# A change to a kernel

A Trainium2 kernel in Tile. Each change is traced through the code before it is run; then its result is given, and at the end why.

## The inputs

From the reference program:

~~~python
D_MODEL = 1024
BATCH = 1
SEQ = 1024
DEPTH = 1
DN_HEADS = 8
DN_DK = 128
DN_DV = 128
DN_CONV = 4
DN_CHUNK = 64
DIL_GROUPS = ((128, 1), (512, 4), (2048, 16))
DIL_HEADS = 4
DIL_DH = 128
ATT_BLOCK = 128
NORM_EPS = 1e-6
N_DIL = len(DIL_GROUPS)
DN_QK_W = DN_HEADS * DN_DK
DN_V_W = DN_HEADS * DN_DV
DIL_W = DIL_HEADS * DIL_DH
PROJ_SIZES = (DN_QK_W, DN_QK_W, DN_V_W, DN_V_W, DN_HEADS, DN_HEADS,
              N_DIL * DIL_W, N_DIL * DIL_W, N_DIL * DIL_W, DIL_W, D_MODEL, D_MODEL)
PROJ_W = sum(PROJ_SIZES)
kernel_name = "hybrid_deltanet_dilated_alibi_block"
_drawn_inputs = setup_inputs
def setup_inputs(seed: int = 0) -> dict:
    key = jax.random.key(seed)
    ks = jax.random.split(key, 12)
    f32 = jnp.float32
    x = jax.random.normal(ks[0], (BATCH, SEQ, D_MODEL), f32)
    norm_w = 1.0 + 0.01 * jax.random.normal(ks[1], (DEPTH, D_MODEL), f32)
    w_in = jax.random.normal(ks[2], (DEPTH, D_MODEL, PROJ_W), f32) * D_MODEL ** -0.5
    conv_w = jax.random.normal(ks[3], (DEPTH, DN_CONV, 2 * DN_QK_W + DN_V_W), f32) * DN_CONV ** -0.5
    a_log = jnp.log(jax.random.uniform(ks[4], (DEPTH, DN_HEADS), f32, 1.0, 16.0))
    dt = jnp.exp(jax.random.uniform(ks[5], (DEPTH, DN_HEADS), f32, np.log(1e-3), np.log(1e-1)))
    dt_bias = dt + jnp.log(-jnp.expm1(-dt))
    dn_norm_w = 1.0 + 0.01 * jax.random.normal(ks[6], (DEPTH, DN_DV), f32)
    w_o_dn = jax.random.normal(ks[7], (DEPTH, DN_V_W, D_MODEL), f32) * DN_V_W ** -0.5
    w_o_dil = jax.random.normal(ks[8], (DEPTH, DIL_W, D_MODEL), f32) * DIL_W ** -0.5
    w_out = jax.random.normal(ks[9], (DEPTH, D_MODEL, D_MODEL), f32) * D_MODEL ** -0.5
    final_norm_w = 1.0 + 0.01 * jax.random.normal(ks[10], (D_MODEL,), f32)
    return {"x": x, "norm_w": norm_w, "w_in": w_in, "conv_w": conv_w, "a_log": a_log,
            "dt_bias": dt_bias, "dn_norm_w": dn_norm_w, "w_o_dn": w_o_dn, "w_o_dil": w_o_dil,
            "w_out": w_out, "final_norm_w": final_norm_w}
def setup_inputs(seed=0):
    import zlib
    import numpy as np
    out = dict(_drawn_inputs(seed))
    spreads = {}
    factors = {'norm_w': 8.0, 'dn_norm_w': 8.0, 'final_norm_w': 5.84}
    for name, (base, spread) in spreads.items():
        noise = np.random.default_rng([zlib.crc32(name.encode()), seed]).standard_normal(out[name].shape)
        drawn = base * np.exp(spread * noise) if base else spread * noise
        out[name] = __import__('jax').numpy.asarray(drawn.astype(out[name].dtype))
    for name, factor in factors.items():
        out[name] = (out[name] * factor).astype(out[name].dtype)
    return out
~~~

## The kernel

This version passes the check below. Parts that the changes do not touch are left out, as marked.

~~~python
import math
from contextlib import ExitStack, contextmanager, nullcontext
import concourse.bass as bass
import concourse.tile as tile
from concourse import mybir
from concourse._compat import with_exitstack
from concourse.masks import make_identity
F32 = mybir.dt.float32
F32R = mybir.dt.float32r
AF = mybir.ActivationFunctionType
OP = mybir.AluOpType
PSUM = bass.MemoryType.PSUM
DRAM = bass.MemoryType.DRAM
S = 1024
D = 1024
EPS = 1e-6
NEG = 1e30
OFF = {"qa": 0, "ka": 1024, "va": 2048, "za": 3072, "ba": 4096, "qb": 4112, "kb": 5648,
       "vb": 7184, "zb": 8720, "ga": 9232, "gb": 10256}
PW = 11280
NH = 8
DIL = ((128, 1), (512, 4), (2048, 16))
AH = 4
AOPS = ("A11", "A12", "A22", "S1", "S2", "S3", "S4")
@with_exitstack
def hybrid_block(ctx: ExitStack, tc: tile.TileContext, x, norm_w, w_in, conv_w, a_log, dt_bias,
                 dn_norm_w, w_o_dn, w_o_dil, w_out, final_norm_w, out):
    nc = tc.nc
    V, A, G, T = nc.vector, nc.scalar, nc.gpsimd, nc.tensor
    consts = ctx.enter_context(tc.tile_pool(name="consts", bufs=1))
    aop_pool = ctx.enter_context(tc.tile_pool(name="aops", bufs=1))
    wp = ctx.enter_context(tc.tile_pool(name="wp", bufs=2))
    dp = ctx.enter_context(tc.tile_pool(name="dp", bufs=5))
    ps = ctx.enter_context(tc.tile_pool(name="ps", bufs=1, space=PSUM))
    dr = ctx.enter_context(tc.tile_pool(name="dr", bufs=1, space=DRAM))
    def pst(tag, bufs=1):
        return ps.tile([128, 512], F32, name="p_" + tag, tag=tag, bufs=bufs)
    def bc(ap, shape):
        return ap.to_broadcast(shape)
    pro = ExitStack()
    hp = pro.enter_context(tc.tile_pool(name="hp", bufs=1))
    def idv(p):
        return p
    def d4():
        return dp.tile([128, 1028], F32, name="d4", tag="d4")
    marks = {}
    @contextmanager
    def band(level):
        saved = tc.cur_priority
        tc.cur_priority = marks.get(level, level * 1000000)
        yield
        marks[level] = tc.cur_priority
        tc.cur_priority = saved
    @contextmanager
    def later(n):
        saved = tc.cur_priority
        tc.cur_priority = saved + n
        yield
        tc.cur_priority = saved
    rows = hp.tile([128, 128], F32, name="rows")
    nwr = hp.tile([1, S], F32, name="nwr")
    xts = []
    def load_x(t):
        xt = aop_pool.tile([128, S], F32, name=f"{('A22', 'S4')[t // 4]}{'HL'[t // 2 % 2]}{t % 2}")
        nc.sync.dma_start(xt, x[0, t * 128:(t + 1) * 128, :])
        xts.append(xt)
    with band(-4):
        V.memset(rows, 0.0)
        for t in range(4):
# ... lines 70 to 72 left out
    ident = consts.tile([128, 128], F32, name="ident")
    neghalf = consts.tile([128, 8], F32, name="neghalf")
    with band(-4):
        make_identity(nc, ident)
        G.memset(neghalf, -0.5)
    ORDER = (("a", "A11", "B11"), ("b", "S2", "T2"), ("a", "A12", "B21"), ("b", "S3", "T3"),
             ("c", "S1", "T1"), ("b", "A22", "T4"), ("c", "S4", "B22"))
    ORDER_LATE = (ORDER[0], ("o", "A12", "B21")) + (ORDER[1],) + ORDER[3:]
    ORDER_LEAD = (ORDER[0], ORDER[2]) + (ORDER[4], ORDER[1], ORDER[3]) + ORDER[5:]
    last_add = [None]
    def gemm_unit(*args, **kw):
        for _ in gemm_steps(*args, **kw):
            pass
    def gemm_steps(ops, raw, nk, dest, after, mid=None, late=False, third=None, ahead=0, lead=None):
        kh = nk // 2
        ko = range(kh)
        b11, b12, b21, b22 = raw(0, 0), raw(1, 0), raw(0, 1), raw(1, 1)
        src = {"B11": b11, "B12": b12, "B21": b21, "B22": b22}
        banks = {}
        seen = dict.fromkeys("abco", 0)
        d = {}
        def add(cb, half, bank):
            dst, vw = d[cb, half]
            last_add[0] = V.tensor_tensor(dst, vw(banks[bank]), dst, OP.add)
        def split(v, first=False):
            eng = G if first else V
            if first:
                wh, wl = (v.rearrange("p (k c) -> p k c", k=4) for v in lead["first"].pop(0))
            else:
                wh = wp.tile([128, 4, 128], F32R, name="wh", tag="wh", bufs=3)
                wl = wp.tile([128, 4, 128], F32R, name="wl", tag="wl", bufs=2)
            A.activation(wh[:, :kh], v, AF.Copy)
            i = eng.tensor_tensor(wl[:, :kh], v, wh[:, :kh].bitcast(F32), OP.subtract)
            if third and seen["b"] == 1:
                with tc.issue_after(i.ins):
                    third()
            return wh, wl
        eng = V if late else G
        t2 = lead["t2"] if lead else wp.tile([128, 4, 128], F32, name="t2", bufs=1)[:, :kh]
        early = [split(b11), split(b21)] if late else []
        def first_sums():
            e = lead["eng"] if lead else eng
            e.tensor_tensor(b12, b22, b12, OP.subtract)
            e.tensor_tensor(t2, b12, b11, OP.add)
            src["T3"], src["T2"] = b12, t2
        if not lead:
            first_sums()
        order = lead["order"] if lead else ORDER_LATE if late else ORDER
        def stationary(p):
            bn = order[p][2]
            if lead and p == 2:
                first_sums()
            if bn == ("T1" if lead else "T3"):
                (lead["eng"] if lead else G).tensor_tensor(b11, b22, t2, OP.subtract)
                G.tensor_tensor(b21, b21, t2, OP.subtract)
                src["T1"], src["T4"] = b11, b21
            return early.pop(0) if early else split(src[bn], lead and lead["first"])
        ready = [stationary(p) for p in range(2 if lead else ahead)]
        if lead:
# ... lines 132 to 134 left out
        for p, (bank, an, bn) in enumerate(order):
            if p + ahead < len(order) and not (lead and p < 2):
                ready.append(stationary(p + ahead))
            wh, wl = ready.pop(0)
            if seen[bank] == 0:
                banks[bank] = pst(lead["bank"][bank] if lead else "o" if bank == "o" else "g" + bank)
            pt = banks[bank]
            new = seen[bank] == 0
# ... lines 143 to 147 left out
            for n, (w, k, m) in enumerate(prods):
                T.matmul(pt, w[:, k], m, start=new and n == 0, stop=n == len(prods) - 1,
                         skip_group_check=not new)
                if ahead and n % 3 == 2 and not (lead and n == len(prods) - 1):
                    yield
            key = (bank, seen[bank])
# ... lines 154 to 156 left out
            elif key == ("b", 1):
                dst, vw = d[1, 0] = dest(1, 0)
                V.tensor_tensor(dst, vw(pt), vw(p1) if vp1 is idv else p1, OP.add)
                if mid:
                    mid()
            elif key == ("o", 1):
                dst, vw = d[0, 0] = dest(0, 0)
                V.tensor_tensor(dst, vw(pt), vw(p1) if vp1 is idv else p1, OP.add)
                after(0, 0)
            elif key == ("a", 2):
                dst, vw = d[0, 0] = dest(0, 0)
                A.activation(dst, vw(pt), AF.Copy)
                after(0, 0)
            elif key == ("b", 2):
                dst, vw = d[1, 1] = dest(1, 1)
                V.tensor_tensor(dst, vw(pt), vw(p1) if vp1 is idv else p1, OP.add)
            if key == (("b", 2) if lead else ("c", 1)):
                add(1, 1, "c")
                after(1, 1)
            elif key == ("b", 3):
                add(0, 1, "b")
                after(0, 1)
            elif key == ("c", 2):
                add(1, 0, "c")
                after(1, 0)
            if lead:
                yield
    weights = [None]
    def raw_tile():
        return wp.tile([128, 4, 128], F32, name="raw", tag="raw", bufs=6)
    def w_raw(w2d, c0, c1, nk, get=raw_tile, which=((0, 0), (1, 1), (1, 0), (0, 1)), tl=None):
        kh = nk // 2
        tl = {} if tl is None else tl
        for i, hf in which:
            tl[i, hf] = get()
            c = (c0, c1)[i]
            weights[0] = nc.sync.dma_start(tl[i, hf][:, :kh], w2d[hf * kh * 128:(hf + 1) * kh * 128, c:c + 128]
                                           .rearrange("(k p) c -> p k c", p=128))
        return lambda cb, hf: tl[cb, hf][:, :kh]
    w2 = w_in[0]
    def powneg(dst, src, n):
        G.tensor_tensor(dst, src, neghalf[:, :n], OP.pow)
    beta = consts.tile([128, NH, 8], F32, name="beta")
    gc = consts.tile([128, NH, 8], F32, name="gc")
    egc = consts.tile([128, NH, 8], F32, name="egc")
    egl = consts.tile([128, NH, 8], F32, name="egl")
    eglc = consts.tile([128, NH, 8], F32, name="eglc")
    gcr_d, egcr_d = (dr.tile([NH, S], F32, name=n) for n in ("gcr_d", "egcr_d"))
    dec_d, decq_d = ([dr.tile([128, 8, 128], F32, name=f"{n}{i}") for i in range(NH)] for n in ("dec", "decq"))
    order = ctx.enter_context(ExitStack())
    order.enter_context(tc.manual_schedule(engines={mybir.EngineType.PE}))
    lead_cols = [OFF["qb"], OFF["kb"]], [OFF["vb"], OFF["qb"] + 512]
    lead_tl = {}, {}
    def hp_raw():
        return hp.tile([128, 4, 128], F32, name="raw1", tag="raw1", bufs=4)
    def lead_raw(u, which):
        return w_raw(w2, *lead_cols[u], 8, (raw_tile, hp_raw)[u], which, lead_tl[u])
    alog_b = consts.tile([128, NH], F32, name="alog_b")
    dtb_b = consts.tile([128, NH], F32, name="dtb_b")
    wba = hp.tile([128, 8, 16], F32, name="wba")
    with band(-4):
        for p in ((0, 0), (0, 1)):
            for u in range(2):
# ... lines 220 to 230 left out
    ones = hp.tile([1, 128], F32, name="ones")
    V.memset(ones, 1.0)
    nwb = [pst("gb"), pst("gc")]
    for i, p in enumerate(nwb):
        T.matmul(p, ones, nwr[:, i * 512:(i + 1) * 512], start=True, stop=True)
    hops = {}
    s1, s2 = ([hp.tile([128, 512], F32, name=f"s{n}{t}") for t in range(4)] for n in "12")
    NAT = {"A11": lambda t: xts[t][:, :512], "A12": lambda t: xts[t][:, 512:], "S1": lambda t: s1[t],
# ... lines 239 to 241 left out
    def normed_rows(t):
        xt = xts[t]
        junk = aop_pool.tile([128, S], F32, name=f"S1{'HL'[t % 2]}0")
        st = hp.tile([128, 2], F32, name="xst", bufs=8)
        with band(-3):
            A.activation(junk, xt, AF.Square, accum_out=st[:, 0:1])
            G.tensor_scalar(st[:, 1:2], st[:, 0:1], 1.0 / D, EPS, OP.mult, OP.add)
            powneg(st[:, 0:1], st[:, 1:2], 1)
        rs[t] = st[:, 0:1]
    def scaled_rows(t, i):
        v = xts[t][:, i * 512:(i + 1) * 512]
        V.scalar_tensor_tensor(v, v, rs[t], nwb[i], OP.mult, OP.mult)
    banks4 = {}
    def turn(n, j, ts=range(4)):
        for t in ts:
            T.transpose(banks4[n, j][:, t * 128:(t + 1) * 128], NAT[n](t)[:, j * 128:(j + 1) * 128], ident)
    def turned_bank(n, j):
        banks4[n, j] = pst(("w", "ch")[j % 2], 2)
    def parts(n, j):
        if j % 2 == 0:
            hops.setdefault(n, [])
            banks4[n] = [aop_pool.tile([128, 2, 512], F32R, name=f"{n}{p}{j // 2}") for p in "HL"]
        h_t, l_t = (v[:, j % 2] for v in banks4[n])
        A.activation(h_t, banks4[n, j], AF.Copy)
        V.tensor_tensor(l_t, banks4[n, j], h_t.bitcast(F32), OP.subtract)
        hops[n].append((h_t, l_t))
    def part_of_rows(n, j):
        turned_bank(n, j)
        turn(n, j)
        parts(n, j)
    with band(-2):
        for t in range(4):
            normed_rows(t)
# ... lines 275 to 283 left out
    more = hp.tile([128, 2, 512], F32R, name="more")
    def lead_stream(units):
        def begin(u):
            b, r = units[u][0], lead_raws[u]
            return gemm_steps(hops, r, 8, lambda cb, hf: b[cb][1](hf), lambda cb, hf: b[cb][2](hf), ahead=1,
                              lead=lead[u])
        lead = [{"t2": hp.tile([128, 4, 128], F32, name="lt2", bufs=2), "order": o, "bank": dict(zip("abc", p)), "eng": e, "first": [
            [t[:, j] for j in range(2)] for t in (aop_pool.tile([128, 2, 512], F32R, name=f"S3{n}{i}") for i in range(2))]
            + ([[more[:, j] for j in range(2)]] if n == "L" else [])}
                for n, o, p, e in (("H", ORDER_LEAD, ("ga", "gb", "gc"), G), ("L", ORDER_LEAD, ("o", "o", "ga"), G))]
        COLS = ((), (0,), (1,), (2, 3))
        def product(u, n=None):
            for i in range(4):
                next(g[u])
                if n:
                    for j in COLS[i]:
                        part_of_rows(n, j)
                yield
        def second_half(t):
            with band(-1):
                normed_rows(t)
                scaled_rows(t, 0)
                scaled_rows(t, 1)
                V.tensor_tensor(s1[t - 4], NAT["S3"](t - 4), NAT["A22"](t - 4), OP.add)
        def sum_s2():
            with band(-3):
                for t in range(4):
                    (V if t > 1 else G).tensor_tensor(s2[t], s1[t], NAT["A11"](t), OP.subtract)
        def sum_s3():
            for t in range(4):
                V.tensor_tensor(NAT["S3"](t), NAT["A11"](t), NAT["S3"](t), OP.subtract)
        def sum_s4():
            for t in range(4):
                V.tensor_tensor(NAT["S4"](t), NAT["A12"](t), NAT["S2"](t), OP.subtract)
# ... lines 318 to 335 left out
        sum_s4()
        for n in ("A22", "S4", None):
            yield from product(1)
            yield from product(0, n)
        yield from product(1)
    ngc = consts.tile([128, NH, 8], F32, name="ngc")
    colp = consts.tile([128, 128], F32, name="colp")
    dnw = colp[:, 96:97]
    def cw(tap, blk):
        return colp[:, tap * 24 + blk:tap * 24 + blk + 1]
    def beta_decay():
        tri = hp.tile([128, 128], F32, name="tri")
        G.memset(tri, 1.0)
        G.affine_select(tri, tri, pattern=[[1, 128]], base=0, channel_multiplier=-1,
                        compare_op=OP.is_ge, fill=0.0)
        lastrow = hp.tile([128, 128], F32, name="lastrow")
        G.memset(lastrow, 1.0)
        G.affine_select(lastrow, lastrow, pattern=[[0, 128]], base=-127, channel_multiplier=1,
                        compare_op=OP.is_ge, fill=0.0)
        wst = hp.tile([128, 12, 32], F32R, name="wst")
        wdf = hp.tile([128, 12, 16], F32, name="wdf")
# ... lines 357 to 360 left out
        bas = dp.tile([128, 1028], F32, name="d4", tag="d4")[:32, :S]
        yield
        for hf, pairs in enumerate(((("A11", 0), ("A12", 4)), (("S1", 0), ("A22", 8)))):
            pba = pst("ch", 2)
            n = 0
            for an, w0 in pairs:
# ... lines 367 to 371 left out
            yield
        pbt = pst("w", 2)
        for t in range(8):
            T.transpose(pbt[:, t * 32:(t + 1) * 32], bas[:, t * 128:(t + 1) * 128], ident[:32, :32])
        pv3 = pbt[:, :256].rearrange("p (c s) -> p c s", s=32)
        ba = hp.tile([128, 8, 16], F32, name="ba")
# ... lines 378 to 380 left out
        g_t = {n: hp.tile([128, NH, 8], F32, name="g_" + n) for n in ("u", "e", "m", "l", "d", "r")}
        V.tensor_tensor(g_t["u"], ba[:, :, 8:16].rearrange("p c h -> p h c"),
                        bc(dtb_b[:, :, None], [128, NH, 8]), OP.add)
        V.tensor_scalar(g_t["m"], g_t["u"], 0.0, None, OP.max)
        V.tensor_scalar(g_t["d"], g_t["u"], -1.0, None, OP.mult)
        V.tensor_tensor(g_t["d"], g_t["d"], g_t["u"], OP.min)
        A.activation(g_t["e"], g_t["d"], AF.Exp)
        ea = hp.tile([128, NH], F32, name="ea")
        A.activation(ea, alog_b, AF.Exp)
        V.tensor_scalar(g_t["u"], g_t["e"], 1.0, None, OP.add)
        A.activation(g_t["l"], g_t["u"], AF.Ln)
        V.tensor_scalar(g_t["d"], g_t["u"], -1.0, None, OP.add)
        V.tensor_tensor(g_t["d"], g_t["e"], g_t["d"], OP.subtract)
        V.reciprocal(g_t["r"], g_t["u"])
# ... lines 395 to 406 left out
        gl = hp.tile([128, 64], F32, name="gl")
# ... lines 408 to 413 left out
        for src, dst in ((gcf, gcr_d), (egc.rearrange("p h c -> p (h c)"), egcr_d)):
# ... lines 415 to 417 left out
            gcr = hp.tile([64, 128], F32, name="gcr", bufs=2)
# ... lines 419 to 423 left out
    oB_d = [dr.tile([128, S], F32, name=f"oB{i}") for i in range(AH)]
    oA_d = [dr.tile([128, S], F32, name=f"oA{i}") for i in range(NH)]
    sg_d = {n: [dr.tile([128, S], F32, name=f"s{n}{i}") for i in range(8)] for n in ("a", "b")}
    def perm(g, ap):
        d = DIL[g][1]
        return ap if d == 1 else ap.rearrange("p (l r) -> p r l", r=d)
    def proj_unit(b0, b1):
        raw = w_raw(w2, b0[0], b1[0], 8)
        bb = (b0, b1)
        gemm_unit(hops, raw, 8, lambda cb, hf: bb[cb][1](hf), lambda cb, hf: bb[cb][2](hf))
    def att_dest(g, t):
        d = DIL[g][1]
        def dest(hf):
            if d == 1:
                return t[:, hf * 512:(hf + 1) * 512], idv
            n = 512 // d
            o = t[:, :S].rearrange("p (r l) -> p r l", r=d)[:, :, hf * n:(hf + 1) * n]
            return o, lambda p: perm(g, p)
        return dest
    def nop(hf):
        pass
    def silu_after(t):
        def f(hf):
            A.activation(t[:, hf * 512:(hf + 1) * 512], t[:, hf * 512:(hf + 1) * 512], AF.Silu)
        return f
    SC = 128.0 ** -0.5
    def attention(g, hh, t, st, nums):
        q, k, v = (t[n, g] for n in "qkv")
        num = ap_.tile([128, S], F32, name="num", bufs=3)
# ... lines 453 to 458 left out
        bias = ap_.tile([128, 256], F32, name="bias", bufs=2)
        G.tensor_scalar(bias[:, :kw], dist_b if banded else dist_2, coef, None, OP.mult)
        vt = ap_.tile([128, 8, 128], F32, name="vt", bufs=1)
        for hf in range(2):
# ... lines 463 to 467 left out
            yield
        blocks = [{} for _ in range(8)]
        def span(m):
            return 256 if banded and (m > 0 if g == 0 else m % 2 == 1) else 128
        def scores(m):
            n = span(m)
            pk = pst("ch", 2)
            T.matmul(pk[:, :n], q[:, m * 128:(m + 1) * 128], k[:, (m + 1) * 128 - n:(m + 1) * 128],
                     start=True, stop=True)
            sm = blocks[m]["sm"] = ap_.tile([128, 256], F32, name="sm")
            c_m, c_d = g * 16 + m, g * 16 + 8 + m
            V.tensor_tensor_reduce(sm[:, :n], pk[:, :n], bias[:, kw - n:kw], -SC, 1e38, OP.add, OP.min,
                                   st[:, c_m:c_m + 1])
            last_exp[0] = A.activation(sm[:, :n], sm[:, :n], AF.Exp, scale=-1.0, bias=st[:, c_m:c_m + 1],
                         accum_out=st[:, c_d:c_d + 1])
        def turned(m):
            n, sm = span(m), blocks[m]["sm"]
            pt = pst("w", 2)
            for i in range(n // 128):
                T.transpose(pt[:, i * 128:(i + 1) * 128], sm[:, i * 128:(i + 1) * 128], ident)
            pT = blocks[m]["pT"] = ap_.tile([128, 256], F32, name="pT")
            V.tensor_copy(pT[:, :n], pt[:, :n])
        def weighted(m):
            n, pT, j = span(m), blocks[m]["pT"], m % 4
            if j == 0:
                blocks[0]["po"] = pst("o")
            po = blocks[0]["po"]
            for i in range(n // 128):
                T.matmul(po[:, j * 128:(j + 1) * 128], vt[:, m + 1 - n // 128 + i],
                         pT[:, i * 128:(i + 1) * 128], start=i == 0, stop=i == n // 128 - 1)
            if j == 3:
                V.tensor_copy(num[:, (m - 3) * 128:(m + 1) * 128], po)
# ... lines 500 to 504 left out
    def merge(hh, st, nums, t):
        zs = t["z", 0]
        pt = pst("w", 2)
        T.transpose(pt[:48, :128], st, ident)
        sr = ap_.tile([48, 128], F32, name="sr", bufs=1)
        V.tensor_copy(sr, pt[:48, :128])
        s_d = dr.tile([3, 2, S], F32, name="s_d", tag="s_d", bufs=2)
        nc.sync.dma_start(s_d.rearrange("g k (m t) -> (g k m) t", t=128), sr)
        cm = ap_.tile([64, 2, 3, 16], F32, name="cm", bufs=1)
# ... lines 514 to 518 left out
        nm = ap_.tile([64, 16], F32, name="nm", bufs=1)
        yield
        def nat(v, g):
            return v.rearrange("p (r s) -> p s r", s=4) if g == 1 else v.rearrange("p (s r) -> p s r", r=4)
# ... lines 523 to 533 left out
        w_d = dr.tile([3, S], F32, name="w_d", tag="w_d", bufs=2)
# ... lines 535 to 539 left out
        for g in range(3):
            wb = ap_.tile([128, S], F32, name="wb", bufs=2)
# ... lines 542 to 551 left out
        nc.sync.dma_start(oB_d[hh], zs[:, :S])
    last_exp = [None]
    def decays(h):
        def row(c):
            r = ap_.tile([128, 2, 128], F32, name="dr", bufs=2)
            nc.sync.dma_start(r.rearrange("p c t -> p (c t)"),
                              gcr_d[h:h + 1, c * 128:(c + 2) * 128].to_broadcast([128, 256]))
            return r
        nxt = row(0)
        for c in range(0, 8, 2):
            yield
            r, e = nxt, ap_.tile([128, 2, 128], F32, name="de", bufs=2)
            if c < 6:
                nxt = row(c + 2)
            with tc.issue_after(last_exp[0].ins):
                for i in range(2):
                    A.activation(e[:, i], r[:, i], AF.Abs, bias=ngc[:, h, c + i:c + i + 1])
# ... lines 569 to 573 left out
    zsp_d = [dr.tile([128, S], F32, name=f"zsp{i}") for i in range(NH)]
    def dn_unit(h, pair, t):
        def dest(n):
            o = 0 if n == "z" else 3
            def f(hf):
                if n not in t:
                    t[n] = d4()
                    if n != "z":
                        V.memset(t[n][:, 0:3], 0.0)
                return t[n][:, o + hf * 512:o + (hf + 1) * 512], idv
            return f
        def z_after(hf):
            v = t["z"][:, hf * 512:(hf + 1) * 512]
            A.activation(v, v, AF.Silu)
            nc.sync.dma_start(zsp_d[h][:, hf * 512:(hf + 1) * 512], v)
# ... lines 589 to 593 left out
            def dest(hf, s=s):
                if not s:
                    s.append(d4())
                return s[0][:, hf * 512:(hf + 1) * 512], idv
            def af(hf, s=s, n=n, j=i + e):
                v = s[0][:, hf * 512:(hf + 1) * 512]
                A.activation(v, v, AF.Sigmoid)
                nc.sync.dma_start(sg_d[n][j][:, hf * 512:(hf + 1) * 512], v)
# ... lines 602 to 606 left out
    def merged_at(i, hf):
        return merged[i // 4][:, hf * 4:hf * 4 + 4, i % 4]
    def tok4(v):
        return v.rearrange("p (b t) -> p b t", t=128)
    def ya_pair(i):
        def block(e):
            t = ya[i]
            def dest(hf):
                if e not in t:
                    t[e] = d4()[:, :S]
                return t[e][:, hs[hf]], idv
            def gated(hf):
                V.tensor_tensor(merged_at(i + e, hf), tok4(t[e][:, hs[hf]]), tok4(t["sg", e][:, hs[hf]]), OP.mult)
            return (i + e) * 128, dest, gated
        return [block(e) for e in range(2)]
    def att_unit(hh, t, pair):
        def spec(n, g):
            def dest(hf):
                if (n, g) not in t:
                    t[n, g] = d4() if n in "qk" or n + str(g) == "v0" and hh == 0 else ap_.tile([128, S], F32, name="av", bufs=3)
                return att_dest(g, t[n, g])(hf)
            def after(hf):
                if n == "z":
                    silu_after(t[n, g])(hf)
            return OFF[n + "b"] + g * 512 + hh * 128, dest, after
        return [spec(*p) for p in pair]
    def att_head(hh, t):
        st = ap_.tile([128, 48], F32, name="st", bufs=2)
        nums = []
        return [attention(g, hh, t, st, nums) for g in range(3)] + [merge(hh, st, nums, t)]
    def unit_stream(units):
        def begin(u):
            b, w2d, ops = u
            raw = w_raw(w2d, b[0][0], b[1][0], 8)
            return gemm_steps(ops, raw, 8, lambda cb, hf: b[cb][1](hf), lambda cb, hf: b[cb][2](hf), ahead=1)
        def phase(i):
            return 0 if i < 5 * AH else 1 if i < len(units) - 4 else 2
# ... lines 644 to 651 left out
                        next(nxt)
                next(cur)
                yield
            for _ in cur:
                pass
    ATT00, ATT0, ATT1, ATT2 = (2.2, 3.13), (2.139, 3.1), (3.042, 4.541), (5.111, 5.892)
    MERGE, DECAY = (6.07, 6.52, 7.104, 7.12, 7.372, 7.42, 7.584, 7.672, 7.72), (2.417, 2.2)
    CONV, INVERSE = (0.34, 0.801), (0.454, 0.707)
    LEVELS, CHAIN = (0.046, 0.307), (0.307, 0.769)
    PREP, LOAD, OUT = (-0.138, -0.053, -0.001, 0.049, 0.07, 0.134, 0.168), 0.919, (0.897, 0.996, 1.233)
    FIRST, RAW, SUMS, GATES = 22, (8, 8, 8), (27, 27, 27), 5
    STAGES, STAGEO, GATED = (0.17, 0.573, 0.409), (0.249, 0.791), -0.257
    BETA = (0.226, 0.481, 1.321, 1.381, 1.945, 1.986, 2.141, 2.161)
    LOADS, SPLITS = (-0.447, -0.196, -0.06), (-0.728, -0.587, -0.448, -0.308, -0.145, -0.026, 0.182)
    events = []
    def spread(step, span, n):
        return [step + span[0] + (span[1] - span[0]) * i / n for i in range(n)]
    def add_stream(gen, positions):
        for p in positions:
            events.append((p, len(events), gen))
# ... lines 672 to 678 left out
    for h in range(NH):
        units += [dn_unit(h, "qk", heads[h]), dn_unit(h, "vz", heads[h])]
        if h == 0:
            units += [gate_pair(*g) for g in gates[:2]]
# ... lines 683 to 687 left out
    add_stream(unit_stream(units), spread(0, (0, len(units)), 28 * len(units)))
    def emit(until=None):
        for p, _, gen in sorted(events, key=lambda e: e[:2]):
            if until is None or p < until:
                next(gen, None)
        for e in list(events):
            if until is None or e[0] < until:
                events.remove(e)
    add_stream(beta_decay(), BETA)
    with band(-2):
        emit(2.25)
    pro.close()
    att = ExitStack()
    ap_ = att.enter_context(tc.tile_pool(name="att", bufs=2, reuse_waits="tile"))
    dist_b = ap_.tile([128, 256], F32, name="dist_b", bufs=1)
    G.iota(dist_b, pattern=[[-1, 256]], base=128, channel_multiplier=1,
           allow_small_or_imprecise_dtypes=True)
    G.affine_select(dist_b, dist_b, pattern=[[-1, 256]], base=128, channel_multiplier=1,
                    compare_op=OP.is_ge, fill=NEG)
    G.affine_select(dist_b, dist_b, pattern=[[1, 256]], base=0, channel_multiplier=-1,
                    compare_op=OP.is_ge, fill=NEG)
    dist_2 = ap_.tile([128, 128], F32, name="dist_2", bufs=1)
    G.iota(dist_2, pattern=[[-1, 128]], base=0, channel_multiplier=1,
           allow_small_or_imprecise_dtypes=True)
    G.affine_select(dist_2, dist_2, pattern=[[-1, 128]], base=0, channel_multiplier=1,
                    compare_op=OP.is_ge, fill=NEG)
# ... lines 714 to 724 left out
    dn = ExitStack()
    dnp = dn.enter_context(tc.tile_pool(name="dn", bufs=1, reuse_waits="tile"))
    wmask = dnp.tile([128, 64], F32, name="wm")
    G.memset(wmask, 1.0)
    wv = wmask.rearrange("p (a b) -> p a b", b=16)
    G.affine_select(wv, wv, pattern=[[-32, 4], [0, 16]], base=0, channel_multiplier=1,
                    compare_op=OP.is_ge, fill=0.0)
    G.affine_select(wv, wv, pattern=[[32, 4], [0, 16]], base=15, channel_multiplier=-1,
                    compare_op=OP.is_ge, fill=0.0)
    blk_d = [dr.tile([4, 16512], F32, name=f"blk{i}") for i in range(2)]
    inv_d = [[dr.tile([4, 16512], F32, name=f"inv{i}{j}") for j in range(2)] for i in range(2)]
    def diag(t):
        a = t[:, :]
        return bass.AP(tensor=a.tensor, offset=a.offset, ap=[[2064, 32], [128, 16], [1, 16]])
    def full(t):
        return t[:, :16384].rearrange("c (i j) -> i c j", j=128)
    def conv(dst, u, blk, hf):
        o = hf * 512
        vw = (lambda a: a.rearrange("p (c t) -> p c t", t=128)) if len(dst.shape) == 3 else idv
        A.activation(dst, vw(u[:, o:o + 512]), AF.Copy, scale=cw(0, blk))
        for tap in range(1, 4):
            V.scalar_tensor_tensor(dst, vw(u[:, o + tap:o + tap + 512]), cw(tap, blk), dst, OP.mult, OP.add)
            if tap == 3:
                A.activation(dst, dst, AF.Silu)
            yield
    def blocks(p):
        return p.rearrange("p (c t) -> p c t", c=4)
    def scaled(e, o, i, col):
        if e == "A":
            for c in range(4):
                A.activation(o[:, c], i[:, c], AF.Copy, scale=col[:, c:c + 1])
        else:
            V.tensor_tensor(o, i, bc(col[:, :, None], [128, 4, 128]), OP.mult)
    def dn_conv(h, hf, t, o):
        c0 = hf * 4
        qk = o["qk"] = dnp.tile([128, 4, 2, 128], F32, name="qk", bufs=3)
        yield from conv(qk[:, :, 0], t["k"], 8 + h, hf)
        yield from conv(qk[:, :, 1], t["q"], h, hf)
        vT = o["vT"] = dnp.tile([128, 512], F32, name="vT")
        yield from conv(vT, t["v"], 16 + h, hf)
    def dn_prep(h, hf, o):
        c0 = hf * 4
        qk, vT = o["qk"], o["vT"]
        R = dnp.tile([128, 4, 128], F32, name="R", tag="R", bufs=2)
        nc.sync.dma_start(R.rearrange("p c t -> p (c t)"),
                          egcr_d[h:h + 1, c0 * 128:(c0 + 4) * 128].to_broadcast([128, 512]))
        am = dnp.tile([128, 4, 128], F32, name="am", bufs=2)
        aq = dnp.tile([128, 4, 128], F32, name="aq", bufs=2)
        nc.sync.dma_start(am, dec_d[h][:, c0:c0 + 4])
        nc.sync.dma_start(aq, decq_d[h][:, c0:c0 + 4])
        qd = qk[:, :, 1]
        yield
        ssq = dnp.tile([128, 2, 4], F32, name="ssq", bufs=2)
        kd = dnp.tile([128, 4, 128], F32, name="kd", bufs=2)
        def square(s):
            pt = pst("w", 2)
            for c in range(4):
                T.transpose(pt[:, c * 128:(c + 1) * 128], qk[:, c, s], ident)
            for c in range(4):
                jk = dnp.tile([128, 128], F32, name="jk", bufs=1)
                A.activation(jk, pt[:, c * 128:(c + 1) * 128], AF.Square, accum_out=ssq[:, s, c:c + 1])
            return pt
        pt = square(0)
        scaled("A", kd, blocks(pt), eglc[:, h, c0:c0 + 4])
        sm = dnp.tile([128, 5, 4], F32, name="sm", bufs=2)
        rk, br, cc, ce, eq = (sm[:, i] for i in range(5))
        V.tensor_scalar(ssq[:, 0], ssq[:, 0], EPS, None, OP.add)
        powneg(rk, ssq[:, 0], 4)
        yield
        for i in range(2):
            pk = pst("w", 2)
            for j in range(2):
                c = 2 * i + j
                T.matmul(pk[:, j * 256:(j + 1) * 256], qk[:, c, 0], qk[:, c].rearrange("p s t -> p (s t)"),
                         start=True, stop=True)
            pv = pk.rearrange("p (c s t) -> p c s t", c=2, s=2)
            for s, m in ((0, am), (1, aq)):
                V.tensor_tensor(m[:, 2 * i:2 * i + 2], pv[:, :, s], m[:, 2 * i:2 * i + 2], OP.mult)
            yield
        V.tensor_tensor(br, rk, beta[:, h, c0:c0 + 4], OP.mult)
        V.tensor_tensor(cc, br, rk, OP.mult)
        V.scalar_tensor_tensor(ce, cc, -1.0, egc[:, h, c0:c0 + 4], OP.mult, OP.mult)
        scaled("A", am, am, cc)
        bd, vd = blk_d[hf], inv_d[hf]
        nc.sync.dma_start(full(bd), am)
        yield
        vp = dnp.tile([128, 4, 128], F32, name="vp", bufs=2)
        pt = pst("w", 2)
        for c in range(4):
            T.transpose(pt[:, c * 128:(c + 1) * 128], vT[:, c * 128:(c + 1) * 128], ident)
        scaled("A", vp, blocks(pt), br)
        yield
        square(1)
        V.tensor_scalar(eq, ssq[:, 1], EPS, 128.0 * EPS, OP.add, OP.mult)
        G.tensor_tensor(qd, qd, R, OP.mult)
        yield
        ab = dnp.tile([32, 16, 16], F32, name="ab")
        nc.sync.dma_start(ab, diag(bd))
        xb = dnp.tile([32, 2, 16, 16], F32, name="xb", bufs=2)
        tp = dnp.tile([32, 64], F32, name="tp")
        G.memset(xb[:, 0], 0.0)
        G.memset(xb[:, 0].rearrange("p i j -> p (i j)")[:, 0:256:17], 1.0)
        for j in range(15):
            ni, nn = 15 - j, j + 1
            tv = tp[:, :ni * nn].rearrange("p (i n) -> p i n", n=nn)
# ... lines 830 to 834 left out
        for s in (1, 0):
            nc.sync.dma_start(diag(vd[s]), xb[:, s])
        o.update(am=am, aq=aq, kd=kd, vp=vp, ce=ce, eq=eq)
    def dn_run(h, hf, o, state):
        c0 = hf * 4
        qk, am, aq, kd, vp, ce = (o[n] for n in ("qk", "am", "aq", "kd", "vp", "ce"))
        qd = qk[:, :, 1]
        X = dnp.tile([128, 4, 128], F32, name="X")
        XT = dnp.tile([128, 4, 128], F32, name="XT")
        for s, m in ((1, XT), (0, X)):
            nc.sync.dma_start(m, full(inv_d[hf][s]))
        yield
        def second(m, b):
            return m.rearrange("p c (a s b) -> p c a s b", s=2, b=b)[:, :, :, 1]
        def cols64(p, n=128):
            return p[:n, :256].rearrange("p (c m) -> p c m", c=4)
        def prod64(lhs, rhs):
            p = pst("ch", 2)
            for c in range(4):
                T.matmul(p[:, c * 64:(c + 1) * 64], lhs[:, c], rhs[:, c], start=True, stop=True)
            return p
        pw = prod64(am, second(XT, 16))
        V.tensor_tensor(Wv, cols64(pw), bc(wmask[:, None, :], [128, 4, 64]), OP.mult)
        yield
        pxt = prod64(X, Wv)
        xv = second(XT, 16)
        V.tensor_tensor(xv, xv, pxt[:, :256].rearrange("p (c a b) -> p c a b", c=4, b=16), OP.subtract)
        yield
        pt = pst("ch", 2)
        for c in range(4):
            T.transpose(pt[:, c * 128:(c + 1) * 128], XT[:, c], ident)
        pw = pst("ch", 2)
        for c in range(4):
            for i in range(2):
                r, q = slice(i * 64, i * 64 + 32), slice(i * 64 + 32, i * 64 + 64)
                T.matmul(pw[r, c * 32:(c + 1) * 32], am[q, c, r], XT[q, c, q], start=True, stop=True)
        A.activation(X, blocks(pt), AF.Copy)
        for r in (slice(0, 32), slice(64, 96)):
            A.activation(W32[r], pw[r, :128].rearrange("p (c m) -> p c m", c=4), AF.Copy)
        yield
        px = pst("ch", 2)
        for c in range(4):
            for i in range(2):
                r = slice(i * 64, i * 64 + 32)
                T.matmul(px[r, c * 32:(c + 1) * 32], X[r, c, r], W32[r, c], start=True, stop=True)
            T.matmul(px[32:64, c * 32:(c + 1) * 32], W32[:32, c], X[:32, c, :32], start=True, stop=True)
        for v, p, q in ((XT, 0, 32), (XT, 64, 96), (X, 32, 0)):
            A.activation(v[p:p + 32, :, q:q + 32], px[p:p + 32, :128].rearrange("p (c m) -> p c m", c=4), AF.Copy,
                         scale=-1.0)
        yield
        pw = pst("ch", 2)
        for c in range(4):
            T.matmul(pw[:64, c * 64:(c + 1) * 64], am[64:, c, :64], XT[64:, c, 64:], start=True, stop=True)
        W = Wv[:64]
        A.activation(W, pw[:64, :256].rearrange("p (c m) -> p c m", c=4), AF.Copy)
        yield
        pxt = pst("ch", 2)
        for c in range(4):
            T.matmul(pxt[:64, c * 64:(c + 1) * 64], X[:64, c, :64], W[:, c], start=True, stop=True)
        A.activation(XT[:64, :, 64:], pxt[:64, :256].rearrange("p (c m) -> p c m", c=4), AF.Copy, scale=-1.0)
        po = pst("o")
        for c in range(4):
            yield
            Sm = state[0]
            if Sm is None:
                rhs = vp[:, c]
            else:
                pk = pst("ch", 2)
                T.matmul(pk[:, :128], qk[:, c, 0], Sm, start=True, stop=True)
                rh = dnp.tile([128, 128], F32, name="rh")
                V.scalar_tensor_tensor(rh, pk[:, :128], ce[:, c:c + 1], vp[:, c], OP.mult, OP.add)
                rhs = rh
            yield
            py = pst("ch", 2)
            T.matmul(py[:, :128], XT[:, c], rhs, start=True, stop=True)
            y = dnp.tile([128, 128], F32, name="y")
            A.activation(y, py[:, :128], AF.Copy)
            yield
            oc = po[:, c * 128:(c + 1) * 128]
            if not (hf == 1 and c == 3):
                pS = pst("ch", 2)
                T.matmul(pS[:, :128], kd[:, c], y, start=True, stop=True)
                Sn = dnp.tile([128, 128], F32, name="Sn", bufs=2)
                if Sm is None:
                    V.tensor_copy(Sn, pS[:, :128])
                else:
                    V.scalar_tensor_tensor(Sn, Sm, egl[:, h, c0 + c:c0 + c + 1], pS[:, :128], OP.mult, OP.add)
                state[0] = Sn
            if Sm is not None:
                T.matmul(oc, qd[:, c], Sm, start=True, stop=False)
            T.matmul(oc, aq[:, c], y, start=Sm is None, stop=True)
        o["po"] = po
    def dn_out(h, hf, o):
        po, eq, vp = o["po"], o["eq"], o["vp"]
        so = dnp.tile([128, 2, 4], F32, name="so")
        for c in range(4):
            jk = dnp.tile([128, 128], F32, name="jk", bufs=1)
            A.activation(jk, po[:, c * 128:(c + 1) * 128], AF.Square, accum_out=so[:, 0, c:c + 1])
        V.scalar_tensor_tensor(so[:, 0], so[:, 0], 1.0 / 128, eq, OP.mult, OP.add)
        powneg(so[:, 1], so[:, 0], 4)
        on = vp
        yield
        scaled("V", on, blocks(po), so[:, 1])
        yield
        pt = pst("w", 2)
        for c in range(4):
            T.transpose(pt[:, c * 128:(c + 1) * 128], on[:, c], ident)
        zv = dnp.tile([128, 512], F32, name="zv", tag="R", bufs=2)
        nc.sync.dma_start(zv, zsp_d[h][:, hf * 512:(hf + 1) * 512])
        V.scalar_tensor_tensor(zv, pt, dnw, zv, OP.mult, OP.mult)
        nc.sync.dma_start(oA_d[h][:, hf * 512:(hf + 1) * 512], zv)
    Wv = dnp.tile([128, 4, 64], F32, name="Wv")
    W32 = dnp.tile([128, 4, 32], F32, name="W32")
    z512 = dnp.tile([128, 4, 128], F32, name="vp", bufs=2)
    G.memset(z512, 0.0)
    for pair in inv_d:
        for t in pair:
            nc.sync.dma_start(full(t), z512)
    def gate_unit(n, i):
        proj_unit(*gate_pair(n, i))
    def steps(positions):
        return [FIRST + 1 + p + min(max(p, 0), 1) for p in positions]
    state = None
    for n in range(2 * NH):
        h, hf = n // 2, n % 2
        state = state if hf else [None]
        o = {}
        add_stream(dn_conv(h, hf, heads[h], o), steps(spread(n - 1, CONV, 13)))
        add_stream(dn_prep(h, hf, o), steps([n + p for p in PREP] + spread(n, INVERSE, 16)))
        add_stream(dn_run(h, hf, o, state), steps([n + LOAD] + spread(n + 1, LEVELS, 7) + spread(n + 1, CHAIN, 12)))
        add_stream(dn_out(h, hf, o), steps([n + 1 + p for p in OUT]))
    END = steps([2 * NH + max(OUT)])[0]
    emit(END + 0.001)
    dn.close()
    fin = ctx.enter_context(tc.tile_pool(name="fin", bufs=1, reuse_waits="tile"))
    def merged_tiles():
        return [fin.tile([128, 8, 4, 128], F32, name=f"merged{i}") for i in range(2)]
    slots = [f"{n}{p}{t}" for n in ("A11", "S2", "A12", "S3", "S1", "A22", "S4") for p in "HL" for t in "01"]
    def stage(lo, hi, ops_d, kb):
        u, v = (fin.tile([128, S], F32, name="sg", bufs=4) for _ in range(2))
# ... lines 975 to 985 left out
    sa_d, so_d = ({n: dr.tile([4, 128, 512], F32, name=f"{m}{n}_d") for n in ("S1", "S2", "S3", "S4")}
                  for m in "ao")
    def load(t, srcs):
        w = S // len(srcs)
        for i, src in enumerate(srcs):
            v = t[:, i * w:(i + 1) * w]
            nc.sync.dma_start(v.rearrange("p (k c) -> p k c", k=src.shape[1]) if len(src.shape) == 3 else v, src)
    def split_block(t, tags, eng=V):
        h_t, l_t = (aop_pool.tile([128, S], F32R, name=tg) for tg in tags)
        A.activation(h_t, t, AF.Copy)
        eng.tensor_tensor(l_t, t, h_t.bitcast(F32), OP.subtract)
        return h_t, l_t
    SEQ = tuple(n for _, n, _ in ORDER)
    def sources(n, src, ops_d, t):
        if n[0] == "S":
            return [ops_d[n][2 * t:2 * t + 2].rearrange("k p c -> p k c")]
        return [src(4 * (n != "A11") + 2 * t + j, int(n == "A22")) for j in range(2)]
    def operand(n, ops, place, tile_of, srcs_of, eng=lambda t: V):
        r = []
        for t in range(2):
            tl = tile_of(n, t)
            if srcs_of:
                load(tl, srcs_of(n, t))
            h_t, l_t = split_block(tl, [f"{place[n]}{p}{t}" for p in "HL"], eng(t))
            r += [(h_t[:, j * 512:(j + 1) * 512], l_t[:, j * 512:(j + 1) * 512]) for j in range(2)]
        ops[n] = r
    def a_src(n, t):
        return sources(n, lambda k, hf: oA_d[k][:, hf * 512:(hf + 1) * 512], sa_d, t)
    def o_src(n, t):
        return sources(n, lambda k, hf: w_out[0, k * 128:(k + 1) * 128, hf * 512:(hf + 1) * 512], so_d, t)
    def d4_tile(n, t):
        return d4()[:, :S]
    wait = [v.rearrange("p a b c -> p (a b c)") for v in merged_tiles()]
    def wait_tile(n, t):
        j = SEQ.index(n)
        return wait[j // 2][:, (j % 2) * 2048 + t * S:(j % 2) * 2048 + (t + 1) * S]
    def stage_a(kb):
        a11, s2, a12, s3 = (wait_tile(n, kb // 2)[:, kb % 2 * 512:][:, :512] for n in SEQ[:4])
        u, s = (fin.tile([128, S], F32, name="sg", bufs=4) for _ in range(2))
# ... lines 1025 to 1049 left out
    def branch_loads(i):
        for e in range(2):
            ya[i]["sg", e] = fin.tile([128, S], F32, name="sg", bufs=4)
            nc.sync.dma_start(ya[i]["sg", e], sg_d["a"][i + e])
        yield
    def allocate_merged():
        merged.extend(merged_tiles())
        yield
    YB = len(units) - 4
# ... lines 1059 to 1073 left out
    def split_w(v, kh=4):
        wh = wp.tile([128, 4, 128], F32R, name="wh", tag="wh", bufs=3)
        wl = wp.tile([128, 4, 128], F32R, name="wl", tag="wl", bufs=2)
        A.activation(wh[:, :kh], v, AF.Copy)
        V.tensor_tensor(wl[:, :kh], v, wh[:, :kh].bitcast(F32), OP.subtract)
        return wh, wl
    def product(banks, w, mov):
        wh, wl = w
        for half, pt in enumerate(banks):
            for i, m in enumerate(mov):
                h_m, l_m = (v[:, half * 512:(half + 1) * 512] for v in m)
                T.matmul(pt, wh[:, i], h_m, start=i == 0, stop=False)
                T.matmul(pt, wh[:, i], l_m, start=False, stop=False)
                T.matmul(pt, wl[:, i], h_m, start=False, stop=i + 1 == len(mov))
    spins = [1]
    def two_banks():
        r = []
        for _ in range(2):
            r.append(pst(*(("ga", 1), ("gb", 1), ("gc", 1), ("o", 1))[spins[0] % 4]))
            spins[0] += 1
        return r
    OSEQ = tuple(n for _, n, _ in ORDER_LATE)
# ... lines 1096 to 1101 left out
    def b_loads(i):
        raw = raw_tile()
        nc.sync.dma_start(raw, w_o_dil[0][:, i * 128:(i + 1) * 128].rearrange("(k p) c -> p k c", p=128))
        sg = fin.tile([128, S], F32, name="sg", bufs=4)
        nc.sync.dma_start(sg, sg_d["b"][i])
        return raw, sg
# ... lines 1108 to 1117 left out
        for hf in range(2):
# ... lines 1119 to 1130 left out
    for i in (0, 2, 4, 6):
        mine = []
        xr, y = [], []
        for e in range(2):
            xr.append(fin.tile([128, S], F32, name="sg", bufs=4))
            nc.sync.dma_start(xr[e], x[0, (i + e) * 128:(i + e + 1) * 128, :])
            y.append(d4()[:, :D])
        st = fin.tile([128, 2, 4], F32, name="fst", bufs=2)
        done = [0, 0]
        last = i == 6
        def residual(xr=xr, y=y):
            G.tensor_tensor(y[1][:, hs[0]], y[1][:, hs[0]], xr[1][:, hs[0]], OP.add)
        def normed(cb, hf, xr=xr, y=y, st=st, done=done, i=i, last=last, mine=mine):
# ... lines 1144 to 1159 left out
            def store(part=(0, 1), y=y[cb], c=s[:, 3:4], o=out[0, (i + cb) * 128:(i + cb + 1) * 128, :], last=last, cb=cb):
                for e in part:
                    q, f = hs[e], fnw[e]
                    if last and cb and e:
                        A.activation(y[:, q], y[:, q], AF.Copy, scale=c)
                    else:
                        V.scalar_tensor_tensor(y[:, q], y[:, q], c, f, OP.mult, OP.mult)
                    if last:
                        nc.sync.dma_start(o[:, q], y[:, q])
                if not last:
                    nc.sync.dma_start(o, y)
# ... lines 1171 to 1177 left out
        def stores(p=pending):
            while p:
                p.pop(0)()
# ... lines 1181 to 1184 left out
_INS = ["x", "norm_w", "w_in", "conv_w", "a_log", "dt_bias", "dn_norm_w", "w_o_dn", "w_o_dil", "w_out",
        "final_norm_w"]
_OUTS = [((1, 1024, 1024), "float32")]
def kernel(**inputs):
# ... lines 1189 to 1195 left out
    for name in _INS:
        a = _np.ascontiguousarray(inputs[name])
        arrays[f"in_{name}_dram"] = a
        args.append(nc.dram_tensor(f"in_{name}_dram", a.shape, _mybir.dt.from_np(a.dtype), kind="ExternalInput").ap())
    for i, (shape, dtype) in enumerate(_OUTS):
        dt = _mybir.dt.from_np(_np.dtype(dtype))
        args.append(nc.dram_tensor(f"out_{i}_dram", shape, dt, kind="ExternalOutput").ap())
# ... lines 1203 to 1208 left out
~~~

## The check

Each version is built for the chip and then run in the instruction-level simulator with its race detector on. The run must end, and the outputs must be finite and agree with the reference within bounds. A version can fail by a data race, a semaphore race, a deadlock, NaN or inf, wrong values, a read of memory that it has not written, or a refusal by the build. The simulator fills memory that was never written with NaN and refuses most reads of bytes that still belong to an earlier tile. Tile gives a tile its slot at its first write; tiles of one tag take their slots in the order in which the code first writes them, while other ready work may be reordered; a deadlock over slots is found when the kernel is built.

## Change 1, to the kernel above

~~~diff
--- before.py
+++ after.py
@@ -116,7 +116,8 @@
             e.tensor_tensor(t2, b12, b11, OP.add)
             src["T3"], src["T2"] = b12, t2
         if not lead:
-            first_sums()
+            with tc.issue_after(last_pow[0].ins) if last_pow[0] and eng is G else nullcontext():
+                first_sums()
         order = lead["order"] if lead else ORDER_LATE if late else ORDER
         def stationary(p):
             bn = order[p][2]
@@ -182,6 +183,7 @@
             if lead:
                 yield
     weights = [None]
+    last_pow = [None]
     def raw_tile():
         return wp.tile([128, 4, 128], F32, name="raw", tag="raw", bufs=6)
     def w_raw(w2d, c0, c1, nk, get=raw_tile, which=((0, 0), (1, 1), (1, 0), (0, 1)), tl=None):
@@ -195,7 +197,7 @@
         return lambda cb, hf: tl[cb, hf][:, :kh]
     w2 = w_in[0]
     def powneg(dst, src, n):
-        G.tensor_tensor(dst, src, neghalf[:, :n], OP.pow)
+        return G.tensor_tensor(dst, src, neghalf[:, :n], OP.pow)
     beta = consts.tile([128, NH, 8], F32, name="beta")
     gc = consts.tile([128, NH, 8], F32, name="gc")
     egc = consts.tile([128, NH, 8], F32, name="egc")
@@ -658,7 +660,7 @@
     MERGE, DECAY = (6.07, 6.52, 7.104, 7.12, 7.372, 7.42, 7.584, 7.672, 7.72), (2.417, 2.2)
     CONV, INVERSE = (0.34, 0.801), (0.454, 0.707)
     LEVELS, CHAIN = (0.046, 0.307), (0.307, 0.769)
-    PREP, LOAD, OUT = (-0.138, -0.053, -0.001, 0.049, 0.07, 0.134, 0.168), 0.919, (0.897, 0.996, 1.233)
+    PREP, LOAD, OUT = (-0.138, -0.053, -0.001, 0.049, 0.07, 0.134, 0.168, 0.3), 0.919, (0.897, 0.996, 1.233)
     FIRST, RAW, SUMS, GATES = 22, (8, 8, 8), (27, 27, 27), 5
     STAGES, STAGEO, GATED = (0.17, 0.573, 0.409), (0.249, 0.791), -0.257
     BETA = (0.226, 0.481, 1.321, 1.381, 1.945, 1.986, 2.141, 2.161)
@@ -774,22 +776,19 @@
         nc.sync.dma_start(aq, decq_d[h][:, c0:c0 + 4])
         qd = qk[:, :, 1]
         yield
-        ssq = dnp.tile([128, 2, 4], F32, name="ssq", bufs=2)
+        ssq = dnp.tile([128, 4], F32, name="ssq", bufs=2)
         kd = dnp.tile([128, 4, 128], F32, name="kd", bufs=2)
-        def square(s):
-            pt = pst("w", 2)
-            for c in range(4):
-                T.transpose(pt[:, c * 128:(c + 1) * 128], qk[:, c, s], ident)
-            for c in range(4):
-                jk = dnp.tile([128, 128], F32, name="jk", bufs=1)
-                A.activation(jk, pt[:, c * 128:(c + 1) * 128], AF.Square, accum_out=ssq[:, s, c:c + 1])
-            return pt
-        pt = square(0)
+        pt = pst("w", 2)
+        for c in range(4):
+            T.transpose(pt[:, c * 128:(c + 1) * 128], qk[:, c, 0], ident)
+        for c in range(4):
+            jk = dnp.tile([128, 128], F32, name="jk", bufs=1)
+            A.activation(jk, pt[:, c * 128:(c + 1) * 128], AF.Square, accum_out=ssq[:, c:c + 1])
         scaled("A", kd, blocks(pt), eglc[:, h, c0:c0 + 4])
         sm = dnp.tile([128, 5, 4], F32, name="sm", bufs=2)
         rk, br, cc, ce, eq = (sm[:, i] for i in range(5))
-        V.tensor_scalar(ssq[:, 0], ssq[:, 0], EPS, None, OP.add)
-        powneg(rk, ssq[:, 0], 4)
+        V.tensor_scalar(ssq, ssq, EPS, None, OP.add)
+        powneg(rk, ssq, 4)
         yield
         for i in range(2):
             pk = pst("w", 2)
@@ -814,9 +813,13 @@
             T.transpose(pt[:, c * 128:(c + 1) * 128], vT[:, c * 128:(c + 1) * 128], ident)
         scaled("A", vp, blocks(pt), br)
         yield
-        square(1)
-        V.tensor_scalar(eq, ssq[:, 1], EPS, 128.0 * EPS, OP.add, OP.mult)
+        A.activation(blocks(vT), qd, AF.Square)
         G.tensor_tensor(qd, qd, R, OP.mult)
+        yield
+        pt = pst("w", 2)
+        for c in range(4):
+            T.matmul(pt[:, c:c + 1], vT[:, c * 128:(c + 1) * 128], ones, start=True, stop=True)
+        V.tensor_scalar(eq, pt[:, :4], EPS, 128.0 * EPS, OP.add, OP.mult)
         yield
         ab = dnp.tile([32, 16, 16], F32, name="ab")
         nc.sync.dma_start(ab, diag(bd))
@@ -843,6 +846,9 @@
         XT = dnp.tile([128, 4, 128], F32, name="XT")
         for s, m in ((1, XT), (0, X)):
             nc.sync.dma_start(m, full(inv_d[hf][s]))
+        for c in range(4):
+            nc.sync.dma_start(Wv[:, c].rearrange("p (a b) -> p a b", b=16),
+                              full(inv_d[hf][1])[:, c].rearrange("i (a s b) -> i a s b", s=2, b=16)[:, :, 1])
         yield
         def second(m, b):
             return m.rearrange("p c (a s b) -> p c a s b", s=2, b=b)[:, :, :, 1]
@@ -853,7 +859,7 @@
             for c in range(4):
                 T.matmul(p[:, c * 64:(c + 1) * 64], lhs[:, c], rhs[:, c], start=True, stop=True)
             return p
-        pw = prod64(am, second(XT, 16))
+        pw = prod64(am, Wv)
         V.tensor_tensor(Wv, cols64(pw), bc(wmask[:, None, :], [128, 4, 64]), OP.mult)
         yield
         pxt = prod64(X, Wv)
@@ -931,7 +937,7 @@
             jk = dnp.tile([128, 128], F32, name="jk", bufs=1)
             A.activation(jk, po[:, c * 128:(c + 1) * 128], AF.Square, accum_out=so[:, 0, c:c + 1])
         V.scalar_tensor_tensor(so[:, 0], so[:, 0], 1.0 / 128, eq, OP.mult, OP.add)
-        powneg(so[:, 1], so[:, 0], 4)
+        last_pow[0] = powneg(so[:, 1], so[:, 0], 4)
         on = vp
         yield
         scaled("V", on, blocks(po), so[:, 1])
@@ -943,6 +949,8 @@
         nc.sync.dma_start(zv, zsp_d[h][:, hf * 512:(hf + 1) * 512])
         V.scalar_tensor_tensor(zv, pt, dnw, zv, OP.mult, OP.mult)
         nc.sync.dma_start(oA_d[h][:, hf * 512:(hf + 1) * 512], zv)
+    ones = dnp.tile([128, 1], F32, name="ones")
+    G.memset(ones, 1.0)
     Wv = dnp.tile([128, 4, 64], F32, name="Wv")
     W32 = dnp.tile([128, 4, 32], F32, name="W32")
     z512 = dnp.tile([128, 4, 128], F32, name="vp", bufs=2)
~~~

### Trace

1. The hunks, in order.
 - `gemm_steps`: `first_sums()` may run inside `tc.issue_after(last_pow[0].ins)`. GpSimd order only.
 - `last_pow = [None]`: a new list.
 - `powneg` now returns its instruction.
 - `PREP` grows from 7 to 8 positions, with 0.3 added.
 - `dn_prep` head: `ssq` becomes [128, 4], and `square` is inlined for s = 0.
 - `dn_prep` tail: `square(1)` becomes a Square into `vT`, a new `yield`, four matmuls against `ones` into a "w" bank, and `eq` from PSUM.
 - `dn_run`: four DMAs load `Wv` from `inv_d[hf][1]`; `prod64(am, Wv)` replaces the strided XT view.
 - `dn_out`: stores `last_pow[0]`.
 - Setup: `ones` [128, 1] in `dnp`, with a memset.

2. Names. `nullcontext` is in the first import line. The `with` item parses as one conditional expression, and `issue_after` is evaluated only if `last_pow[0]` is set. `last_pow` is bound after the `def` of `gemm_steps` but before `lead_stream` or `unit_stream` is driven, so the closure finds it. `powneg` returns what `G.tensor_tensor` returns; the code already takes `.ins` from such a return in `i = eng.tensor_tensor(...)` followed by `tc.issue_after(i.ins)`.

3. Can the new edge form a cycle? `last_pow[0]` is set when `dn_out` is traced, so at any `first_sums` it names an instruction traced earlier. The edge runs backward in trace order. The pow needs `so`, which needs `po`, whose matmuls are earlier in the hand-ordered PE stream than the products that need T2 and T3 of this unit. For a late unit `eng` is V and the null context is used. For a lead unit this branch is not entered. Every new dependency points back in the trace, and `first_sums` contains no `yield`, so the context cannot leak into another generator. Both instructions it covers are on GpSimd, the engine of the pow, and the edge replaces no data wait.

4. Segments of `dn_prep`. The yields before `ab` were: after the loads, after `powneg`, two in the product loop, after the `bd` store, after `vp`, after the q square. That is 7, against 7 entries of `PREP`. Now there are 8 yields against 8 entries. The 16 `INVERSE` positions therefore still meet the same code. The last is about n + 0.691, before `LOAD` at n + 0.919, so the `diag(vd[s])` stores are still traced before `dn_run` loads them. Part of the j loop is left out, but the diff leaves it alone.

5. The `vT` slot: one buffer. Unit n: `dn_conv` fills it, segment 6 of prep transposes it (n + 0.134), segment 7 overwrites it with Square (n + 0.168), and segment 8 reads it (n + 0.3). When is the next `vT` created? Each conv yields three times, so the v conv starts at the 7th `next`, i = 6, at n + 0.34 + 0.461·6/13 = n + 0.553. Is any access of the old tile traced after that? No, 0.3 < 0.553. `steps` is increasing, so n = 0 (0.6 against 1.106), a middle n and n = 15 keep the order. A read of the old tile traced after 0.553 would have left an old reader behind a new writer; the one at 0.3 does not.

6. Values of `eq`. `qd = qk[:, :, 1]` is [128, 4, 128] and `blocks(vT)` is [128, 4, 128] with c outer. The partition is the channel and the free index is the token. The Trainium skill's TensorE page says a matmul gives `lhsT.T @ rhs`. So `vT[:, c*128:(c+1)*128]` with `ones` [128, 1] gives, per token partition, the sum over 128 channels of q². The old code transposed and summed along the free axis, the same quantity in the same [token, chunk] layout. The scalar operation is unchanged: add EPS, multiply by 128·EPS. The Square is traced before `G.tensor_tensor(qd, qd, R, OP.mult)`, so it sees undecayed q; Tile orders that write after the ScalarE read. The transposes of v into `vp` precede the overwrite, also as a tracked hazard.

7. The PSUM side. Four matmuls, each `start=True`, write columns 0 to 3 of one bank. The PSUM page says `first_mm` clears the bits over the whole bank, not the data, so columns 0 to 2 survive column 3's start; no group accumulates over several matmuls. VectorE reads only `pt[:, :4]`, all written on all 128 partitions. The "w" tile is created and last read within segment 8, so the two-buffer rotation gets no tile held across a yield. All operands are F32 in SBUF, with output N = 1.

8. `ones`. The earlier `ones` is [1, 128] in `hp`, used by the `nwb` matmuls at once. `ones = dnp.tile([128, 1], ...)` rebinds the same local. Which object does `dn_prep` see? Its generators first run in `emit(END + 0.001)`, after the rebinding and the memset, so [128, 1], written. `beta_decay` has its last position at 2.161 and is driven by `emit(2.25)` before `pro.close()`, so it could only have seen the old one. The printed lines after the rebinding have no other use. The growth is one 4-byte column plus padding; the total cannot be formed from the printed tiles.

9. `ssq` and `sm`. `ssq[:, c:c + 1]` is written for c = 0..3, then `V.tensor_scalar(ssq, ...)`, then `powneg(rk, ssq, 4)` with `rk` [128, 4] and `neghalf[:, :4]`. Shapes agree. The old `ssq[:, 1]` has no reader left. `eq` is last read at n + 1.897; `sm` of n + 2 is created at n + 1.947. With two buffers that stays in order.

10. The `Wv` load, shape and content. `full(inv_d[hf][1])` is [128, 4, 128]; `[:, c]` gives [128, 128]; splitting as (a s b) with s = 2, b = 16 gives a = 4, and `[:, :, 1]` leaves [128, 4, 16]. The target `Wv[:, c]` split by b = 16 is [128, 4, 16]. `XT` is loaded from index 1 as well (`(1, XT)`), so `Wv[:, c]` holds exactly the columns `second(XT, 16)` gave. Both sides have partitions in dim 0 of the SBUF side and a contiguous last dim of 64 bytes. 512 runs per DMA are far below the DMA page's 65,535 per engine. The DRAM bytes outside the diagonal were zeroed by `full(t), z512`, so nothing unwritten is read.

11. Who still uses `Wv` when the DMA lands? In `dn_run(n-1)`, `Wv` and its alias `W = Wv[:64]` are used in segments 2 to 7; even the seventh LEVELS position is below n + 0.307. The load for n is traced at n + 0.919, and its own first product at n + 1.046. Trace order is therefore old readers, DMA, product, then `V.tensor_tensor(Wv, cols64(pw), ...)`. The last overwrites `Wv` after four matmuls that have read it, and it also needs their result `pw`. Tile's tile history gives each semaphore.

12. DRAM order: the `diag` stores of n overlap the odd 16-column blocks read here. The stores are `bass.AP` on the same tensor, and the `XT` load already relies on that tracking; does the narrower view escape it? Its range starts at c·16512 + 16 and spans the chunk, and blocks at 2064·i with odd i fall inside. The read names the same DRAM tile and really overlaps, so Tile's access history has an edge to draw. The stores of n + 2 to the same buffer come after this read in the trace and wait for it.

13. Weighing. The riskiest new access is the reuse of `vT` for the squares; it closes on the v conv of n + 1 starting at n + 0.553, after the matmuls at n + 0.3. Next is `Wv` as a DMA target, closed by `LOAD` at 0.919 after the last `W` read before 0.307. Remaining doubt lies in unseen uses of `ones` and in pool space. The forecast is that the version will build, run and agree.

Verdict before the run: it passes the check (chance of passing: 88 in 100).

### Result

The version passed the check.

## Why change 1 passed

A near version deadlocked:

~~~text
DeadlockException: Deadlock detected!
Tile vp_6401 (needed by I-6402, InstActivation from kernel.py::789) is waiting for a slot of tag 'vp' (without tag= or offset=, a tile's tag is its name) of pool 'dn' (bufs=2); all of that tag's slots are held by vp_5599, vp_6010.
Tile R_6751 (needed by I-6752, InstDMACopy from kernel.py::771) is waiting for a slot of tag 'R' (without tag= or offset=, a tile's tag is its name) of pool 'dn' (bufs=2); all of that tag's slots are held by R_6351, zv_6551.
[cut]
~~~

From that version to this one:

~~~diff
--- before.py
+++ after.py
@@ -661,5 +661,5 @@
     CONV, INVERSE = (0.34, 0.801), (0.454, 0.707)
     LEVELS, CHAIN = (0.046, 0.307), (0.307, 0.769)
-    PREP, LOAD, OUT = (-0.138, -0.053, -0.001, 0.049, 0.07, 0.134, 0.168), 0.919, (0.897, 0.996, 1.233)
+    PREP, LOAD, OUT = (-0.138, -0.053, -0.001, 0.049, 0.07, 0.134, 0.168, 0.3), 0.919, (0.897, 0.996, 1.233)
     FIRST, RAW, SUMS, GATES = 22, (8, 8, 8), (27, 27, 27), 5
     STAGES, STAGEO, GATED = (0.17, 0.573, 0.409), (0.249, 0.791), -0.257
@@ -786,6 +786,4 @@
             A.activation(jk, pt[:, c * 128:(c + 1) * 128], AF.Square, accum_out=ssq[:, c:c + 1])
         scaled("A", kd, blocks(pt), eglc[:, h, c0:c0 + 4])
-        vp = dnp.tile([128, 4, 128], F32, name="vp", bufs=2)
-        A.activation(vp, qd, AF.Square)
         sm = dnp.tile([128, 5, 4], F32, name="sm", bufs=2)
         rk, br, cc, ce, eq = (sm[:, i] for i in range(5))
@@ -809,9 +807,6 @@
         bd, vd = blk_d[hf], inv_d[hf]
         nc.sync.dma_start(full(bd), am)
-        pt = pst("w", 2)
-        for c in range(4):
-            T.matmul(pt[:, c:c + 1], vp[:, c], ones, start=True, stop=True)
-        V.tensor_scalar(eq, pt[:, :4], EPS, 128.0 * EPS, OP.add, OP.mult)
-        yield
+        yield
+        vp = dnp.tile([128, 4, 128], F32, name="vp", bufs=2)
         pt = pst("w", 2)
         for c in range(4):
@@ -819,5 +814,11 @@
         scaled("A", vp, blocks(pt), br)
         yield
+        A.activation(blocks(vT), qd, AF.Square)
         G.tensor_tensor(qd, qd, R, OP.mult)
+        yield
+        pt = pst("w", 2)
+        for c in range(4):
+            T.matmul(pt[:, c:c + 1], vT[:, c * 128:(c + 1) * 128], ones, start=True, stop=True)
+        V.tensor_scalar(eq, pt[:, :4], EPS, 128.0 * EPS, OP.add, OP.mult)
         yield
         ab = dnp.tile([32, 16, 16], F32, name="ab")
~~~

The delicate place is the squares of q: the summing matmuls sit at a fixed point in PE's hand-ordered stream (`tc.manual_schedule`), so whatever they wait for must not need a later PE instruction.

In the near version `A.activation(vp, qd, AF.Square)` made the first write of `vp` at n - 0.053, and the matmuls read it at n + 0.07. The tag has `bufs=2`, so that write needs the slot of unit n - 2. `on = vp` keeps that tile alive until `dn_out`'s transposes, at (n - 2) + 2.233 = n + 0.233, later on PE. PE waits for the square, the square for the slot, the slot for PE. The message fits: `vp_6401`, needed by an activation, with `vp_5599` and `vp_6010` holding both slots, likely units 2, 0 and 1. The `R_6751` line is likely a consequence: `zv_6551` needs those blocked transposes.

The passing version writes `A.activation(blocks(vT), qd, AF.Square)` into a tile it already holds. `vp` is first written at n + 0.134, and PE first needs it, directly or through `rh`, in `dn_run` at n + 1.307, past the transposes at n + 0.233. The matmuls at n + 0.3 precede the next `vT` at n + 0.553. The rule, slot at first write plus fixed PE order, comes from the task's statement of Tile, the code and the message.

On a chip. No chip run of this version is shown, and a pass in the simulator leaves that open.

The trace in hindsight. The forecast was right. Step 5 decided it: `vT` has one buffer, its last reader is at n + 0.3, and 0.34 + 0.461·6/13 gives 0.553 for the next tile. Step 4's eight yields against eight `PREP` entries recount correctly, as do 1.897 against 1.947 in step 9 and the 512 runs in step 10. Step 2 is false in "`nullcontext` is in the first import line": it is in the second, after `import math`. The trace never set `vp`'s two slots against PE order, the constraint that the near version broke. The pass settles step 13's doubts about unseen uses of `ones` and pool space for the build.

To carry over. When a temporary feeding a hand-ordered PE instruction is placed in a rotating tag, check that the reader releasing the needed slot comes earlier in PE's order than the new instruction. Here the tile two units back was still owed a transpose.
